# A change to a kernel

A Trainium2 kernel in Tile. Each change is traced through the code before it is run; then its result is given, and at the end why.

## The reference

~~~python
import numpy as np
def setup_inputs():
    batch, seq, dim = 32, 512, 1024
    return {
        "x": np.random.randn(batch, seq, dim).astype(np.float32),
        "divisor": float(dim),
    }
def reference(x: np.ndarray, divisor: float) -> np.ndarray:
    return (np.sum(x, axis=-1) / divisor).astype(np.float32)
import numpy as _np_drawn
_drawn = setup_inputs
def setup_inputs():
    _np_drawn.random.seed(247205658)
    return _drawn()
~~~

## The kernel

This version passes the check below.

~~~python
import copy
import dataclasses
from contextlib import ExitStack
import concourse.bass as bass
import concourse.tile as tile
from concourse import bass_utils, mybir
from concourse._compat import with_exitstack
F32 = mybir.dt.float32
ADD = mybir.AluOpType.add
COPY = mybir.ActivationFunctionType.Copy
AX = mybir.AxisListType.X
SP = mybir.EngineType.SP
def start_loads_at_once(nc):
    first, body = nc.main_func.blocks[0], nc.main_func.blocks[1]
    loads = []
    for i in body.instructions:
        if i.engine == SP:
            if type(i).__name__ != "InstDMACopy" or (i.sync_info and i.sync_info.on_wait):
                break
            loads.append(i)
    names = {i.name for i in loads}
    assert names
    body.instructions = [i for i in body.instructions if i.name not in names]
    at = next(
        k for k, i in enumerate(first.instructions) if i.engine == SP and type(i).__name__ == "InstDrain"
    )
    first.instructions = first.instructions[:at] + loads + first.instructions[at:]
def with_sync(i, on_wait=None, on_update=None):
    s = i.sync_info
    return copy.replace(
        i,
        sync_info=mybir.SyncInfo(
            on_wait=s.on_wait if on_wait is None else on_wait,
            on_update=s.on_update if on_update is None else on_update,
        ),
    )
def latest_wait_first(nc):
    def rank(i, w):
        own = {"DVE": "DVE_", "Activation": "Activation_", "SP": "DVE_", "Pool": "DVE_"}
        if w.ant_name.startswith("DMAHW") and i.engine != SP:
            return 0
        return 1 if w.ant_name.startswith(own.get(str(i.engine).split(".")[-1], "?")) else 2
    for block in nc.main_func.blocks[1:2]:
        block.instructions = [
            with_sync(i, on_wait=tuple(sorted(i.sync_info.on_wait, key=lambda w: rank(i, w))))
            if i.sync_info and len(i.sync_info.on_wait) > 1
            else i
            for i in block.instructions
        ]
def close_while_storing(nc, landed):
    body, end = nc.main_func.blocks[1], nc.main_func.blocks[-1]
    store = [i for i in body.instructions if i.engine == SP and type(i).__name__ == "InstDMACopy"][-1]
    (lane,) = store.sync_info.on_update
    drain = end.instructions[0]
    assert drain.engine == SP and type(drain).__name__ == "InstDrain"
    needs = {w.id: w for w in drain.sync_info.on_wait}
    assert needs[lane.id].wait_value > lane.update_value
    needs[lane.id] = dataclasses.replace(
        needs[lane.id], wait_value=needs[lane.id].wait_value - lane.update_value
    )
    (done,) = [w for w in store.sync_info.on_wait if w.ant_name.startswith("DVE_")]
    assert needs[done.id].wait_value == done.wait_value
    del needs[done.id]
    own = dict(sync_type="semaphore", id=landed.num, ant_name=landed.name)
    add = mybir.SyncUpdate(update_mode="sem-add-imm", update_value=16, **own)
    sub = mybir.SyncUpdate(update_mode="sem-sub-imm", update_value=16, **own)
    last = nc.sync.wait_ge(landed, 16).ins
    assert nc.main_func.blocks[-1].instructions[-1].name == last.name
    body.instructions = [i for i in body.instructions if i.name != store.name]
    end.instructions = [
        with_sync(store, on_wait=store.sync_info.on_wait, on_update=(add,)),
        with_sync(drain, on_wait=tuple(needs.values())),
        *end.instructions[1:-1],
        with_sync(last, on_update=(sub,)),
    ]
@with_exitstack
def kernel_body(
    ctx: ExitStack,
    tc: tile.TileContext,
    x: bass.AP,
    divisor: float,
    out: bass.AP,
):
    nc = tc.nc
    landed = nc.alloc_semaphore("landed")
    nc.at_finalize(start_loads_at_once)
    nc.at_finalize(latest_wait_first)
    nc.at_finalize(lambda nc: close_while_storing(nc, landed))
    xf = x.flatten_outer_dims()
    N, D = xf.shape
    P = nc.NUM_PARTITIONS
    scale = 1.0 / float(divisor)
    J = N // P
    assert J * P == N
    F, L = 16, 16
    M = J - F - L
    W = M + L
    x_first = bass.AP(tensor=x.tensor, offset=0, ap=[[F * D, P], [D, F], [1, D]])
    x_main = bass.AP(tensor=x.tensor, offset=P * F * D, ap=[[W * D, P], [D, M], [1, D]])
    x_last = bass.AP(tensor=x.tensor, offset=P * F * D + M * D, ap=[[W * D, P], [D, L], [1, D]])
    o_first = bass.AP(tensor=out.tensor, offset=0, ap=[[F, P], [1, F]])
    o_main = bass.AP(tensor=out.tensor, offset=P * F, ap=[[W, P], [1, M]])
    o_last = bass.AP(tensor=out.tensor, offset=P * F + M, ap=[[W, P], [1, L]])
    first = [(2, 0), (14, 0)]
    main = [(14, 0)] * 5 + [(14, 4), (12, 5)]
    last = [(9, 4), (4, 2), (2, 1)]
    assert sum(n for n, _ in first) == F
    assert sum(n for n, _ in main) == M and sum(n for n, _ in last) == L - 1
    pad = ctx.enter_context(tc.tile_pool(name="pad", bufs=1))
    pad.tile([P, 224], F32, name="pad")
    bulk = ctx.enter_context(tc.tile_pool(name="bulk", bufs=3))
    one = ctx.enter_context(tc.tile_pool(name="one", bufs=1))
    psum = ctx.enter_context(tc.tile_pool(name="junk", bufs=4, space=bass.MemoryType.PSUM))
    c = 512
    t4 = one.tile([P, 4, D], F32, name="t4")
    t2 = one.tile([P, 2, D], F32, name="t2")
    pa = one.tile([P, 768], F32, name="pa")[:, :c]
    pb = one.tile([P, D - c + 16], F32, name="pb")[:, : D - c + 2]
    res0 = one.tile([P, F], F32, name="res0")
    res = one.tile([P, M], F32, name="res")
    fin = one.tile([P, L], F32, name="fin")
    nc.gpsimd.memset(pb[:, D - c :], 0.0)
    def load(dst, src):
        tc.keep_in_program_order(nc.sync.dma_start(out=dst, in_=src))
    def act_sum(dst, src, by=1.0):
        junk = psum.tile([P, D], F32, name="junk")
        nc.scalar.activation(junk, src, COPY, scale=by, accum_out=dst)
    def dve_mean(dst, src, by=scale):
        h = src.shape[-1] // 2
        nc.vector.tensor_tensor_reduce(
            out=src[:, :h], in0=src[:, :h], in1=src[:, h:], scale=by, scalar=0.0,
            op0=ADD, op1=ADD, accum_out=dst,
        )
    for loads, src, dst in ((first, x_first, res0), (main, x_main, res)):
        j = 0
        for rows, on_act in loads:
            t = bulk.tile([P, 14, D], F32, name="t")
            load(t[:, :rows, :], src[:, j : j + rows, :])
            d = rows - on_act
            for i in range(d, rows):
                act_sum(dst[:, j + i : j + i + 1], t[:, i, :])
            nc.vector.reduce_sum(out=dst[:, j : j + d], in_=t[:, :d, :], axis=AX)
            j += rows
        nc.gpsimd.tensor_scalar_mul(out=dst, in0=dst, scalar1=scale)
    j = 0
    for rows, on_act in last:
        t = bulk.tile([P, 14, D], F32, name="t")[:, :rows, :] if rows > 4 else t4 if rows == 4 else t2
        load(t, x_last[:, j : j + rows, :])
        d = rows - on_act
        for i in range(rows):
            if i < d:
                dve_mean(fin[:, j + i : j + i + 1], t[:, i, :])
            else:
                act_sum(fin[:, j + i : j + i + 1], t[:, i, :], by=scale)
        j += rows
    load(pa, x_last[:, j, :c])
    load(pb[:, : D - c], x_last[:, j, c:])
    tc.keep_in_program_order(nc.sync.dma_start(out=o_first, in_=res0))
    tc.keep_in_program_order(nc.sync.dma_start(out=o_main, in_=res))
    dve_mean(pb[:, D - c : D - c + 1], pa, by=1.0)
    dve_mean(fin[:, j:], pb)
    tc.keep_in_program_order(nc.sync.dma_start(out=o_last, in_=fin))
_INS = ['x', 'divisor']
_OUTS = [((32, 512), 'float32')]
_NUMBERS = {'divisor': 1024.0}
def kernel(**inputs):
    import numpy as _np
    import concourse.bacc as _bacc
    import concourse.tile as _tile
    from concourse import mybir as _mybir
    from concourse.bass_utils import run_bass_kernel_spmd as _run
    nc = _bacc.Bacc("TRN2", target_bir_lowering=False, num_devices=1)
    arrays, args = {}, []
    for name in _INS:
        if name in _NUMBERS:
            args.append(_NUMBERS[name])
            continue
        a = _np.ascontiguousarray(inputs[name])
        if a.dtype.kind in "iu":
            a = a.astype(_np.int64)
        arrays[f"in_{name}_dram"] = a
        args.append(nc.dram_tensor(f"in_{name}_dram", a.shape, _mybir.dt.from_np(a.dtype), kind="ExternalInput").ap())
    for i, (shape, dtype) in enumerate(_OUTS):
        dt = _mybir.dt.from_np(_np.dtype(dtype))
        args.append(nc.dram_tensor(f"out_{i}_dram", shape, dt, kind="ExternalOutput").ap())
    with _tile.TileContext(nc) as tc:
        kernel_body(tc, *args)
    r = _run(nc, [arrays], core_ids=[0])
    got = tuple(r.results[0][f"out_{i}_dram"] for i in range(len(_OUTS)))
    return got[0]
~~~

## The check

Each version is built for the chip and then run in the instruction-level simulator with its race detector on. The run must end, and the outputs must be finite and agree with the reference within bounds. A version can fail by a data race, a semaphore race, a deadlock, NaN or inf, wrong values, a read of memory that it has not written, or a refusal by the build. The simulator fills memory that was never written with NaN and refuses most reads of bytes that still belong to an earlier tile. Tile gives a tile its slot at its first write; tiles of one tag take their slots in the order in which the code first writes them, while other ready work may be reordered; a deadlock over slots is found when the kernel is built.

## Change 1, to the kernel above

~~~diff
--- before.py
+++ after.py
@@ -10,6 +10,8 @@
 COPY = mybir.ActivationFunctionType.Copy
 AX = mybir.AxisListType.X
 SP = mybir.EngineType.SP
+DVE = mybir.EngineType.DVE
+POOL = mybir.EngineType.Pool
 def start_loads_at_once(nc):
     first, body = nc.main_func.blocks[0], nc.main_func.blocks[1]
     loads = []
@@ -26,7 +28,7 @@
     )
     first.instructions = first.instructions[:at] + loads + first.instructions[at:]
 def with_sync(i, on_wait=None, on_update=None):
-    s = i.sync_info
+    s = i.sync_info or mybir.SyncInfo(on_wait=(), on_update=())
     return copy.replace(
         i,
         sync_info=mybir.SyncInfo(
@@ -49,29 +51,48 @@
         ]
 def close_while_storing(nc, landed):
     body, end = nc.main_func.blocks[1], nc.main_func.blocks[-1]
+    own = dict(sync_type="semaphore", id=landed.num, ant_name=landed.name)
+    def update(mode, value):
+        return (mybir.SyncUpdate(update_mode=mode, update_value=value, **own),)
     store = [i for i in body.instructions if i.engine == SP and type(i).__name__ == "InstDMACopy"][-1]
     (lane,) = store.sync_info.on_update
-    drain = end.instructions[0]
+    (done,) = [w for w in store.sync_info.on_wait if w.ant_name.startswith("DVE_")]
+    others = tuple(w for w in store.sync_info.on_wait if w is not done)
+    result = [i for i in body.instructions if i.engine == DVE and i.sync_info and i.sync_info.on_update][-1]
+    (count,) = result.sync_info.on_update
+    assert (count.id, count.update_mode, count.update_value) == (done.id, "sem-inc", 1)
+    drain, *rest = end.instructions
     assert drain.engine == SP and type(drain).__name__ == "InstDrain"
     needs = {w.id: w for w in drain.sync_info.on_wait}
     assert needs[lane.id].wait_value > lane.update_value
     needs[lane.id] = dataclasses.replace(
         needs[lane.id], wait_value=needs[lane.id].wait_value - lane.update_value
     )
-    (done,) = [w for w in store.sync_info.on_wait if w.ant_name.startswith("DVE_")]
     assert needs[done.id].wait_value == done.wait_value
-    del needs[done.id]
-    own = dict(sync_type="semaphore", id=landed.num, ant_name=landed.name)
-    add = mybir.SyncUpdate(update_mode="sem-add-imm", update_value=16, **own)
-    sub = mybir.SyncUpdate(update_mode="sem-sub-imm", update_value=16, **own)
-    last = nc.sync.wait_ge(landed, 16).ins
+    needs[done.id] = dataclasses.replace(done, wait_value=done.wait_value - 1)
+    def first(engine, among):
+        i = next(i for i in among if i.engine == engine)
+        assert type(i).__name__ == "InstDrain"
+        return i
+    enter, gather = first(SP, rest), first(POOL, rest)
+    last = nc.sync.wait_ge(landed, 17).ins
     assert nc.main_func.blocks[-1].instructions[-1].name == last.name
-    body.instructions = [i for i in body.instructions if i.name != store.name]
+    body.instructions = [
+        with_sync(i, on_update=update("sem-inc", 1)) if i.name == result.name else i
+        for i in body.instructions
+        if i.name != store.name
+    ]
+    issued = dataclasses.replace(done, id=landed.num, ant_name=landed.name, wait_value=1)
     end.instructions = [
-        with_sync(store, on_wait=store.sync_info.on_wait, on_update=(add,)),
-        with_sync(drain, on_wait=tuple(needs.values())),
-        *end.instructions[1:-1],
-        with_sync(last, on_update=(sub,)),
+        with_sync(drain, on_wait=others),
+        enter,
+        with_sync(store, on_wait=(issued,), on_update=update("sem-add-imm", 16)),
+        *(
+            with_sync(i, on_wait=tuple(needs.values())) if i.name == gather.name else i
+            for i in rest
+            if i.name not in (enter.name, last.name)
+        ),
+        with_sync(last, on_update=update("sem-sub-imm", 17)),
     ]
 @with_exitstack
 def kernel_body(
~~~

### Trace

1. The diff in order.
 - New constants `DVE` and `POOL` name engines only.
 - `with_sync` accepts an instruction whose `sync_info` is empty.
 - `close_while_storing` splits the last store's waits into `done` (the DVE count) and `others`, and finds `result`, the last updating DVE instruction.
 - The DVE entry in `needs` drops by one instead of being deleted, and `needs` moves from the SP drain to `gather`, the first Pool drain of the end block.
 - `result` increments `landed` by 1 in place of the DVE semaphore. The store waits for `landed` at 1 and adds 16. The final wait becomes 17 and the subtraction 17.
 - SP order becomes: drain with `others`, `enter`, store, the remaining SP instructions, final wait. No tile, shape, pool tag or PSUM bank changes.

2. Which instruction is `result`? The last DVE work in the source is `dve_mean(fin[:, j:], pb)`, with j = 9 + 4 + 2 = 15. It reads the column of `pb` that `dve_mean(pb[:, D - c : D - c + 1], pa, by=1.0)` writes, so it cannot be scheduled before that one. With N the final DVE count, `needs[done.id].wait_value == done.wait_value` shows that the store waited for N, the last count the drain needed. The new assertion requires `result` to increment that same semaphore by one. So `result` is the Nth increment, and the printed assertions hold this together.

3. Is anyone left waiting for DVE at N? The store had that wait, which is removed: its tuple is now `(issued,)`. The tail drain had it too, now `wait_value=done.wait_value - 1`. Any other waiter would need to consume the result of `result`, and `fin` is read only by the last store. The first 14 + 1 values of `fin` do not wait on `result`. DVE stops at N-1, and that is the most any wait requires.

4. Does `landed` at 1 still cover the earlier DVE writes to `fin`? The old wait at N counted all of them. The new one counts only the last instruction's increment. DVE writes to `fin` come from 5 rows of the nine-row load, 2 of the four-row load, 1 of the two-row load, and column 15. The last mean reads the `pb` column its predecessor wrote, a same-engine read after write. The Trainium skill's VectorE page says the pipeline drain does not make such a read safe and names a semaphore among the things that remove the stale read. Tile generates that dependency, and `latest_wait_first` ranks DVE waits on `DVE_` names. In source order the predecessor is tick N-1, so its wait is for N-1, which includes every earlier tick. If the scheduler had put another row's mean between the two, the wait value would be smaller, but that mean would still stand ahead on a strict FIFO engine. The source places the `pa` mean after all those rows, and `pa` is loaded after them on a queue kept in program order. The chain therefore covers columns 0 to 14 in the expected schedule.

5. What about the ACT writes to `fin` (4, 2 and 1 rows)? Their wait is in `store.sync_info.on_wait` and is not `done`, so it falls in `others`. The line `with_sync(drain, on_wait=others)` puts it earlier on the same SP sequencer. A store issued after that instruction inherits it. Any wait for the store's former DMA lane travels the same way.

6. Can different increments meet a wait on `landed`?
 - Start: 0. `result` completes: 1. The store's wait at 1 passes.
 - The store's DMA adds 16 in all. On HWDGE part of that can arrive at once, without data, and the rest as each engine lands.
 - Before the store is issued no DMA increment exists, so only DVE can satisfy 1.
 - 17 needs 1 + 16: no subset reaches it. The final wait thus covers the whole DMA.
 - The subtraction of 17 follows on the instruction that waited for 17, returning to 0. The store's wait at 1 is earlier on SP, so the subtraction cannot undercut it.

7. Is the mixed use legal? The DMA rules ask for a dedicated semaphore, at 0 at first DMA use, with waits at multiples of 16. Here it stands at 1 when the DMA starts and the wait is 17. The reason given for counting to 16 is that an intermediate value does not show which bytes landed; with an ordered offset of 1, 17 is the full count. Whether the builder or simulator enforces the zero start is not printed. The DMA increment itself is still 16 and the compute increment 1. This stays as the residual risk.

8. Does moving `needs` off SP let the tail clear a semaphore too early? In the new end block, Pool's first drain waits for all the lanes and engines in `needs`, with the last store's lane reduced by its own update. A tail barrier that Pool joins cannot finish before those counts arrive. The DVE instruction `result` is not in those counts, but DVE reaches its own part of the tail only after its body, so its wait at N-1 has passed before a clear after the barrier. SP's `others` waits precede `enter`. The store after `enter` touches only `landed`, which Tile's tail did not clear in the passing kernel: there the store's addition already ran beside the tail. The barrier's instructions themselves are not printed.

9. Could replacing `on_wait` on `gather` erase a barrier wait? `with_sync` overwrites waits and keeps updates. The instruction is asserted to be an `InstDrain`, and the change to `with_sync` for an empty `sync_info` fits a bare drain. The gathering waits would then stand on later Pool instructions, which remain in `rest`. Their exact form is left out.

10. Is there a cycle? SP's store waits for DVE's `result`, which waits for DVE ticks and input loads. The loads were issued earlier on SP. DVE needs nothing from the end block. Pool waits for loads, the two earlier output stores and engine counts, all issued ahead of the end block. If `enter` signals arrival, SP signals before the store; if a later instruction does, SP signals after issuing it. Both terminate.

11. List handling: `rest` is taken before `wait_ge` appends `last`, and the filter excludes it anyway. `enter` is emitted once and removed from `rest`. Only `enter` and the store move ahead; order within each other engine is kept. `result` is replaced by name and `store` removed by name, so neither appears twice.

12. Weighing: no certain fault was found. The riskiest new access is the store's read of `fin` behind `landed` at 1. It is closed by `with_sync(i, on_update=update("sem-inc", 1)) if i.name == result.name` together with the last mean's dependence on the `pb` column, and by `on_wait=others` for ACT. The unseen barrier and the shared semaphore leave some doubt, first as a semaphore race. The forecast is that the version passes.

Verdict before the run: it passes the check (chance of passing: 79 in 100).

### Result

The version deadlocked.

~~~text
DeadlockException: Deadlock detected!
simulate(): machine quiescent with 5 timeline(s) still parked — deadlock:
  Core 0: SP is stuck at I-198 (Drain, just before kernel.py:183): DVE_49 (Sem104) is 18 and must be >= 19. Everything found on this core that adds to it has run; DVE I-262 (ISA, kernel.py:151) is the last in program order.
  Core 0: PE is stuck at I-202 (EventSemaphore): barrier_Pool_Activation_PE_DVE_SP_release (Sem97) is 0 and must be >= 1. PL I-209 (EventSemaphore, just before kernel.py:207) would add 4, but comes 1 instruction after I-208, where PL is stuck; 1 more instruction would add to it.
  Core 0: ACT is stuck at I-200 (EventSemaphore, just after kernel.py:148): barrier_Pool_Activation_PE_DVE_SP_release (Sem97) is 0 and must be >= 1. PL I-209 (EventSemaphore, just before kernel.py:207) would add 4, but comes 1 instruction after I-208, where PL is stuck; 1 more instruction would add to it.
  Core 0: DVE is stuck at I-204 (EventSemaphore, just after kernel.py:151): barrier_Pool_Activation_PE_DVE_SP_release (Sem97) is 0 and must be >= 1. PL I-209 (EventSemaphore, just before kernel.py:207) would add 4, but comes 1 instruction after I-208, where PL is stuck; 1 more instruction would add to it.
  Core 0: PL is stuck at I-208 (EventSemaphore, just before kernel.py:207): barrier_Pool_Activation_PE_DVE_SP_gather (Sem96) is 3 and must be >= 4. SP I-205 (Drain, just before kernel.py:183) would add 1, but comes 1 instruction after I-198, where SP is stuck; 4 more instructions would add to it.
~~~

## Trying a fix

SP stands at drain I-198 for `DVE_49` at 19, while DVE has reached 18. The count is 2 + 7 reductions, then 5 + 2 + 1 row means and the `pa` and `pb` means: 19. The change moves the nineteenth increment to `landed`, so 19 never comes. I-198 directly precedes I-205, which is `enter`, so it is `drain` with `on_wait=others`. `others` should exclude `done`, but tests `w is not done`. The two reads of `store.sync_info.on_wait` likely give distinct objects, so nothing is excluded. SP then never reaches I-205; the gather stays at 3 of 4, holding Pool, and the release holds PE, ACT and DVE. The repair must exclude that wait by its semaphore number, as `needs` already does. Other printed filters compare names, engines or ids.

~~~diff
--- before.py
+++ after.py
@@ -58,5 +58,5 @@
     (lane,) = store.sync_info.on_update
     (done,) = [w for w in store.sync_info.on_wait if w.ant_name.startswith("DVE_")]
-    others = tuple(w for w in store.sync_info.on_wait if w is not done)
+    others = tuple(w for w in store.sync_info.on_wait if w.id != done.id)
     result = [i for i in body.instructions if i.engine == DVE and i.sync_info and i.sync_info.on_update][-1]
     (count,) = result.sync_info.on_update
~~~

Comparing ids drops the wait for 19 whether or not the objects are fresh, and keeps the ACT waits. SP passes the drain, adds the fourth gather count, and its store waits for `landed` at 1. Pool already got past its drain with DVE at 18. What the deadlock may have hidden is a race on `fin` or `landed` beside the tail; the last mean's dependence on the `pa` mean and the full count 17 speak against it. A pass is likely. Chance of passing: 87 in 100.

The patched version passed the check.

The run confirms that matching by id cures the fault: each wait is met, and the checker saw no race on `fin` or `landed`. It also bears out the "likely" about distinct objects: the store has one wait on the DVE semaphore, and the two filters differ only if the second read gave another object for it. How the library builds these objects is not shown. Its "must exclude that wait by its semaphore number" is too strong, since `ant_name` would also tell the waits apart. The patch gives up nothing of the change. The patched version was not run on a chip.

## Why change 1 failed

A wait must not exceed what its semaphore's increments supply. The rule comes from the message and the code. The debugging page of the Trainium skill lists unsatisfiable semaphore waits as a cause of hangs, so a chip would hang too (not run). Before change 1 the last DVE instruction still incremented its own semaphore, so the store's wait for the full count could be met.

The trace in hindsight. Step 1 went wrong. It said that the change splits the store's waits into `done` and `others`, and it did not quote or test `if w is not done`. Step 5 is right that the ACT wait is in `others` and precedes the store, but it did not ask whether `others` still held the DVE wait. Step 3 carried the same assumption: it concluded that N-1 is the most any wait requires, though the drain receives `others`. Step 10 was right that there is no cycle, but its conclusion that both orders terminate is false for the same reason: it left out SP's own wait on the tail drain.

The printed lines gave grounds for doubt. `done` comes from one read of `store.sync_info.on_wait` and `others` from another, while the surrounding code matches by value: `i.name != store.name`, `i.name == result.name`, `needs[lane.id]`. Asking what happens if the identity test keeps everything gives a drain waiting for N on a counter that step 3 itself stops at N-1.

Step 9's expectation that a gathering wait stands on a later Pool instruction agrees with the message, and the patched version passed with the wait on `gather` replaced.

To carry over. When an edit takes an increment away from a semaphore, follow every wait on that semaphore, those in moved or filtered tuples included, and confirm that none asks for more than the remaining increments supply. Distrust a filter by `is` over an attribute of a library object that is read twice.
